# A change to a kernel

A Trainium2 kernel in Tile. Each change is traced through the code before it is run; then its result is given, and at the end why.

## The inputs

From the reference program:

~~~python
D_MODEL = 1024
BATCH = 1
SEQ = 512
DEPTH = 2
CHUNK = 64
N_MIXERS = 2
N_CONV_LAYERS = (DEPTH + 1) // 2
N_SSD_LAYERS = DEPTH // 2
N_MOD = 6
EPS = 1e-6
SC_WIDTH = 3
M_EXPAND = 2
M_D_INNER = M_EXPAND * D_MODEL
M_HEAD_DIM = 64
M_N_HEADS = M_D_INNER // M_HEAD_DIM
M_N_GROUPS = 8
M_HEADS_PER_GROUP = M_N_HEADS // M_N_GROUPS
M_D_STATE = 128
M_CONV_WIDTH = 4
M_CONV_DIM = M_D_INNER + 2 * M_N_GROUPS * M_D_STATE
M_IN_DIM = M_D_INNER + M_CONV_DIM + M_N_HEADS
SSD_CHUNK = CHUNK
D_FF = -(-8 * D_MODEL // (3 * 256)) * 256
kernel_name = "hybrid_shortconv_ssd_streaming_trunk"
_drawn_inputs = setup_inputs
def setup_inputs(seed: int = 0) -> dict:
    key = jax.random.key(seed)
    ks = jax.random.split(key, 20)
    f32 = jnp.float32
    nrm = lambda k, shape, scale: jax.random.normal(k, shape, f32) * scale
    dt_init = jnp.exp(jax.random.uniform(ks[11], (N_SSD_LAYERS, M_N_HEADS), f32,
                                         np.log(1e-3), np.log(1e-1)))
    return {
        "x": nrm(ks[0], (BATCH, SEQ, D_MODEL), 1.0),
        "c": nrm(ks[1], (BATCH, D_MODEL), 1.0),
        "ada_w": nrm(ks[2], (D_MODEL, DEPTH * N_MOD * D_MODEL), 0.5 * D_MODEL ** -0.5),
        "ada_b": nrm(ks[3], (DEPTH * N_MOD * D_MODEL,), 0.02),
        "norm_g": 1.0 + nrm(ks[4], (DEPTH, 4, D_MODEL), 0.02),
        "a_w_in": nrm(ks[5], (N_CONV_LAYERS, D_MODEL, 3 * D_MODEL), D_MODEL ** -0.5),
        "a_conv_w": nrm(ks[6], (N_CONV_LAYERS, SC_WIDTH, D_MODEL), SC_WIDTH ** -0.5),
        "a_w_out": nrm(ks[7], (N_CONV_LAYERS, D_MODEL, D_MODEL), D_MODEL ** -0.5),
        "m_w_in": nrm(ks[8], (N_SSD_LAYERS, D_MODEL, M_IN_DIM), D_MODEL ** -0.5),
        "m_conv_w": nrm(ks[9], (N_SSD_LAYERS, M_CONV_WIDTH, M_CONV_DIM), M_CONV_WIDTH ** -0.5),
        "m_conv_b": nrm(ks[10], (N_SSD_LAYERS, M_CONV_DIM), 0.02),
        "m_dt_bias": dt_init + jnp.log(-jnp.expm1(-dt_init)),
        "m_a_log": jnp.log(jax.random.uniform(ks[12], (N_SSD_LAYERS, M_N_HEADS), f32, 1.0, 16.0)),
        "m_d": 1.0 + nrm(ks[13], (N_SSD_LAYERS, M_N_HEADS), 0.1),
        "m_norm_g": 1.0 + nrm(ks[14], (N_SSD_LAYERS, M_D_INNER), 0.02),
        "m_w_out": nrm(ks[15], (N_SSD_LAYERS, M_D_INNER, D_MODEL), M_D_INNER ** -0.5),
        "f_w_in": nrm(ks[16], (DEPTH, D_MODEL, 2 * D_FF), D_MODEL ** -0.5),
        "f_w_out": nrm(ks[17], (DEPTH, D_FF, D_MODEL), D_FF ** -0.5),
    }
def setup_inputs(seed=0):
    import zlib
    import numpy as np
    out = dict(_drawn_inputs(seed))
    spreads = {}
    factors = {'norm_g': 2.715, 'm_conv_b': 8.0, 'm_d': 28.264, 'm_norm_g': 42.831}
    for name, (base, spread) in spreads.items():
        noise = np.random.default_rng([zlib.crc32(name.encode()), seed]).standard_normal(out[name].shape)
        drawn = base * np.exp(spread * noise) if base else spread * noise
        out[name] = __import__('jax').numpy.asarray(drawn.astype(out[name].dtype))
    for name, factor in factors.items():
        out[name] = (out[name] * factor).astype(out[name].dtype)
    return out
~~~

## The kernel

This version passes the check below. Parts that the changes do not touch are left out, as marked.

~~~python
from contextlib import ExitStack
import concourse.bass as bass
import concourse.tile as tile
from concourse import mybir
from concourse.masks import make_identity, make_upper_triangular
from concourse._compat import with_exitstack
F32 = mybir.dt.float32
F32R = mybir.dt.float32r
AF = mybir.ActivationFunctionType
ALU = mybir.AluOpType
AX = mybir.AxisListType
PSUM = bass.MemoryType.PSUM
DRAM = bass.MemoryType.DRAM
P = 128
T = 512
D = 1024
KD = D // P
DFF = 2816
NF = DFF // P
DIN = 2048
NH = 32
# ... lines 22 to 26 left out
HALVES = (slice(0, 256), slice(256, 512))
FULL = slice(0, 512)
MUL, ADD, SUB = ALU.mult, ALU.add, ALU.subtract
NS = 16
# ... lines 31 to 39 left out
):
    nc = tc.nc
    dma = nc.sync.dma_start
# ... lines 43 to 50 left out
    hp = ctx.enter_context(tc.tile_pool(name="hp", bufs=1))
    def mm_ps(name):
        return ps.tile([P, T], F32, tag="mm", name=name, bufs=4)
    def aux_ps(name, shape=(P, T)):
# ... lines 55 to 70 left out
    csil = consts.tile([P, KD], F32, name="csil")
# ... lines 72 to 79 left out
    def turned(rws, cls, n):
        pt = aux_ps("ptr")
        pe.transpose(pt[:, :n], rws[:n, :], ident[:n, :n])
        dve.tensor_copy(cls, pt[:, :n])
    def other_vectors(stage):
# ... lines 85 to 90 left out
        yield
        dve.tensor_copy(d_rows, d16.unsqueeze(2).to_broadcast([16, 2, HD]))
        yield
# ... lines 94 to 97 left out
        yield
# ... lines 99 to 102 left out
    def ada_madd(acc, w, k):
        if k == 0:
            dve.tensor_scalar(acc, w, csil[:, 0:1], None, MUL)
        else:
            dve.scalar_tensor_tensor(acc, w, csil[:, k:k + 1], acc, MUL, ADD)
    ada_p = []
    def make_four(four):
        pool.tensor_tensor(four[:, 0:64], ident[:, 0:64], ident[:, 64:128], ADD)
        pool.tensor_tensor(four[:, 64:96], four[:, 0:32], four[:, 32:64], ADD)
        for c0 in (0, 32, 96):
            pool.tensor_copy(four[:, c0:c0 + 32], four[:, 64:96])
    def ada_fold(acc, dst):
        dve.tensor_reduce(dst, acc.rearrange("p (b r) -> p b r", r=32), axis=AX.X, op=ADD, apply_transpose=True)
    def ada_fin(col0, part, bank=aux_ps):
        q = col0 // P
        pt = bank("ada_ps")
        pe.matmul(pt[:, :32], four, part, start=True, stop=True)
        yield
        for b in range(4):
            r = slice(b * 32, (b + 1) * 32)
            dve.tensor_tensor(mods[r, q:q + KD], pt[r, :32].rearrange("p (q b) -> p q b", b=4)[:, :, b],
                              adab[r, q:q + KD], ADD)
        s, r = divmod(q, 24)
        kind = r // 8
        if kind == 1:
            dve.scalar_tensor_tensor(acol[:, s * 8:s * 8 + KD], mods[:, q:q + KD], 1.0, ncol(s, 0, 0, KD), ADD, MUL)
        elif kind == 2:
            dve.tensor_mul(gcol[:, s * 8:s * 8 + KD], mods[:, q:q + KD], ncol(s, 1, 0, KD))
        yield
# ... lines 132 to 135 left out
    def ada_stage(j0, n, stage):
        res = []
        for b in range(2):
            c0 = b * D + j0 * P
            parts = []
            for q in range(n):
                st = stage()
                rows = slice(q * D // n, (q + 1) * D // n)
                dma(st, ada_w[rows, c0:c0 + n * P].rearrange("(k p) f -> p k f", p=P))
                parts.append(st)
# ... lines 146 to 152 stand in the diff
        for b in range(2):
            if b and j == 0:
                yield
            n = KD // len(staged[b])
            for k in range(KD):
# ... lines 158 to 161 left out
        yield
        act.copy(acc.rearrange("p a b -> p (a b)"), pa[:, :256])
        yield
        for b in range(2):
            pe.transpose(pa[:, 256 + b * P:256 + (b + 1) * P], acc[:, b, :], ident)
        yield
        sums = small(2)
        dve.tensor_reduce(sums, pa[:, 256:512].rearrange("p (b g r) -> p b g r", b=2, r=32)[:, :, :, 0],
                          axis=AX.X, op=ADD)
        dve.tensor_add(m2, sums, b2)
        dve.scalar_tensor_tensor(acol[:, j:j + 1], mods[:, 8 + j:9 + j], 1.0, ncol(0, 0, j), ADD, MUL)
        yield
    def split_w(src, dst, nk):
        act.copy(dst[:, 0, :nk, :], src)
        dve.tensor_tensor(dst[:, 1, :nk, :], src, dst[:, 0, :nk, :].bitcast(F32), SUB)
    def load_w(srcs, nk=KD, k0=0, later=None):
        st = wst_p.tile([P, 8, 256], F32, tag="wst", name="wst")
        o = 0
        for m, c0, n in srcs:
            dma(st[:, :nk, o:o + n], m[k0 * P:(k0 + nk) * P, c0:c0 + n].rearrange("(k p) f -> p k f", p=P))
            o += n
        res = []
        for b in range(o // P):
# ... lines 185 to 188 left out
            else:
                later.append((lambda sw=sw, w=w: act.copy(w[:, 0, :nk, :], sw),
                              lambda sw=sw, w=w: dve.tensor_tensor(w[:, 1, :nk, :], sw,
                                                                   w[:, 0, :nk, :].bitcast(F32), SUB)))
            res.append(w)
        return res
    def load_wo(m, hf, k0, nk, later=None, stage=None):
        src = m[k0 * P:(k0 + nk) * P, hf * T:(hf + 1) * T].rearrange("(k p) f -> p k f", p=P)
        if stage is None:
            st = wst_p.tile([P, 4, T], F32, tag="wst", name="wsto")
            dma(st[:, :nk, :], src)
        res = []
        for k in range(0, nk, 2):
# ... lines 202 to 204 left out
            else:
                sk = stage()
                dma(sk, src[:, k:k + 2, :])
# ... lines 208 to 211 left out
            res += [(k0 + k, w, 0), (k0 + k + 1, w, 1)]
        return res
    def load_lead(srcs, tile4, later=None):
        st = wst_p.tile([P, 8, 256], F32, tag="wst", name="wst")
        o = 0
        for m, c0, n in srcs:
            dma(st[:, :, o:o + n], m[:, c0:c0 + n].rearrange("(k p) f -> p k f", p=P))
# ... lines 219 to 223 left out
        for b in range(o // P):
            parts = [tile4([P, 2, 4, P], F32R, "whl4") for _ in range(2)]
            for i, w in enumerate(parts):
# ... lines 227 to 299 left out
""".split()
    LATE = 3
    def out_begin(s, w, get_act, K, gg, xn_tile, first, lead, after, stage=None, ys=None, held=None):
        ys = [None, None] if ys is None else ys
        held = {} if held is None else held
        mk = (mm_ps, aux_ps) if first == "mm" else (aux_ps, mm_ps)
        def mm_tiles(hf, ks, tiles, get=get_act):
# ... lines 307 to 329 left out
        class Boundary:
# ... lines 331 to 423 left out
            def lo(self, hi, j):
# ... lines 425 to 438 left out
            def run(self, step):
# ... lines 440 to 442 left out
                do = getattr(self, kind + ("_" if kind in ("yg", "xn", "u") else ""))
# ... lines 444 to 464 left out
        for part in (first, second):
# ... lines 466 to 471 left out
    class Units:
        FACTORS = {"P1": ("X", 0, "A"), "P2": ("X", 4, "B"), "P3": ("S", 0, "C"), "P4": ("Z", 4, "A"),
# ... lines 474 to 479 left out
        def cols(self, u, f, kh=None):
            c0 = u % 2 * DFF + (4 + u // 2 * 2 + f) * P
# ... lines 482 to 516 left out
        def moving(self, q, k, hl):
            if q in ("P1", "P2"):
                return self.h[k + (4 if q == "P2" else 0)][:, hl, HALVES[0]]
            if q == "P3":
                return self.h[4 + k][:, hl, HALVES[1]]
            i = ("P5", "P6", "P7", "P4").index(q)
            return self.tq[i // 2][:, i % 2, hl, k, :]
        def product(self, u, q):
            kind, k0, r = self.FACTORS[q]
            if q in self.FIRST:
                self.banks[r, u] = (aux_ps if r == "B" else mm_ps)(f"s{r}")
            dst, w = self.banks[r, u][:, HALVES[0]], self.wts[kind, u]
            for k in range(4):
                for i, (wl, al) in enumerate(((0, 0), (0, 1), (1, 0))):
                    pe.matmul(dst, w[:, wl, k0 + k, :], self.moving(q, k, al), skip_group_check=True,
# ... lines 532 to 536 left out
        def keep(self, u, r, f, part):
            act.copy(self.out_of(u, f)[:, part], self.banks[r, u][:, HALVES[0]])
        def c11(self, u):
            o, lo = self.out_of(u, 0), HALVES[0]
            dve.tensor_add(o[:, lo], self.banks["B", u][:, lo], o[:, lo])
        def c12(self, u):
            o, f, (lo, hi) = self.out_of(u, 0), 4 + u // 2 * 2, HALVES
            dve.tensor_add(o[:, hi], self.banks["C", u][:, lo], o[:, hi])
# ... lines 545 to 549 left out
        def c22(self, u):
            o, (lo, hi) = self.out_of(u, 1), HALVES
            dve.scalar_tensor_tensor(o[:, hi], self.banks["A", u][:, lo], -1.0, o[:, hi], MUL, SUB)
            if u % 2 == 0:
                act.activation(o[:, hi], o[:, hi], AF.Silu)
        def c21(self, u):
            o, f, lo = self.out_of(u, 1), 5 + u // 2 * 2, HALVES[0]
            act.activation(o[:, lo], self.banks["A", u][:, lo], AF.Copy if u % 2 else AF.Silu, scale=-1.0)
# ... lines 558 to 562 left out
    class Values:
        def __init__(self, h, tq, va, vb):
            self.h, self.tq, self.va, self.vb = h, tq, va, vb
            self.half = [slice(2 * b, 2 * b + 2) for b in range(2)]
        def value(self, j):
            dst = self.va[:, j, :] if j < 4 else self.vb[j // 2 - 2][:, j % 2, :]
# ... lines 569 to 571 left out
        def hi(self, i, src, ks=slice(0, 4), sign=1.0):
            act.activation(self.dst(i, ks)[0], src, AF.Copy, scale=sign)
        def lo(self, i, src, ks=slice(0, 4), sign=1.0):
            hi, lo = self.dst(i, ks)
            if sign == 1.0:
                dve.tensor_tensor(lo, src, hi.bitcast(F32), SUB)
            else:
                dve.scalar_tensor_tensor(lo, src, sign, hi.bitcast(F32), MUL, SUB)
        def first(self):
            va, (lo, hi) = self.va, HALVES
            dve.tensor_tensor(va[:, :, lo], va[:, :, lo], va[:, :, hi], SUB)
        def sums(self, b):
# ... lines 584 to 589 stand in the diff
            self.hi(3, vb[:, :, lo], k)
            self.lo(3, vb[:, :, lo], k)
    def whole():
# ... lines 593 to 601 stand in the diff
        sums_p, first_p = ExitStack(), ExitStack()
        gx = ph.enter_context(tc.tile_pool(name="gx", bufs=1, side="right", reuse_waits="tile"))
# ... lines 604 to 609 stand in the diff
        def gg_tile():
            return gx.tile([P, D], F32, tag="gg", name="gg", bufs=1)
        def tile4(shape, dtype, name):
# ... lines 613 to 620 left out
        ss = tmp.tile([P, 4], F32, tag="ss4", name="ss", bufs=1)
        xn = [hp.tile([P, D], F32, tag=f"h{4 + t}", name=f"xn{t}") for t in range(4)]
        lead_src = {}
        xf2s = ([ada_p[0].tile([P, 2, T], F32, tag="ada", name="xf") for _ in range(3)]
                + [gx.tile([P, 2, T], F32, tag="gg", name="xf", bufs=1)])
        def lead_load(kp, step=2):
            st = lead_src[kp] = wst_p.tile([P, 2, 768], F32, tag="wst", name="wst_l")
            for k in range(0, 2, step):
                yield
                for i, c0 in enumerate((D, 2 * D, 0)):
                    dma(st[:, k:k + step, i * 256:(i + 1) * 256],
                        w_in0[kp * 256 + k * P:kp * 256 + (k + step) * P, c0:c0 + 256]
                        .rearrange("(k p) f -> p k f", p=P))
            yield
# ... lines 635 to 638 left out
        def lead_split(kp, ks, q, part):
            w, src = lead[kp][q], lead_src[kp][:, ks, (slice(0, T), slice(T, 768))[q]]
            if part == 0:
                act.copy(w[:, 0, ks, :], src)
            else:
                dve.tensor_tensor(w[:, 1, ks, :], src, w[:, 0, ks, :].bitcast(F32), SUB)
        def rows_stat(t, cols, eng, acc):
            if eng is act:
                act.activation(xn[t][:, cols], xt[t][:, cols], AF.Square, accum_out=acc)
            else:
                dve.scalar_tensor_tensor(xn[t][:, cols], xt[t][:, cols], 1.0, xt[t][:, cols], MUL, MUL,
                                         accum_out=acc)
# ... lines 651 to 656 left out
        def rows_root(t, acc, bias=eps_t):
            act.activation(ss[:, t:t + 1], acc, AF.Sqrt, bias=bias, scale=1.0 / D)
# ... lines 659 to 661 left out
        def stage_cols(j0, n):
            cols = ada_stage(j0, n, lambda: actp.tile([P, 8 // n, n * P], F32, tag="a", name="ada_st0"))
            staged.extend([(q, cols) for q in range(n)])
        xf = [xf2s[j // 2][:, j % 2, :] for j in range(KD)]
# ... lines 666 to 673 left out
        def busy(dst, n):
            for _ in range(n):
                pe.matmul(dst, ident, ident, start=True, stop=True)
        def ffn_lead(i, tile4):
            w1 = f_w_in[i]
            return [lambda later=None, c0=c0: load_lead([(w1, c0, 256)], tile4, later) for c0 in (0, DFF, 256)]
        def all_of(loads):
            return lambda: [w for load in loads for w in load()]
        def ffn_after(i):
            return lambda: load_w([(f_w_in[i], DFF + 256, 256)])
        with tc.manual_schedule(engines={PE_ENGINE, mybir.EngineType.SP, mybir.EngineType.Activation,
# ... lines 685 to 691 left out
            load = lead_load(0, 1)
# ... lines 693 to 735 left out
            for j in range(KD - 1):
# ... lines 737 to 740 left out
            for j in range(KD - 1):
# ... lines 742 to 744 left out
            def acc_of(i):
                if lead_ps[i] is None:
                    lead_ps[i] = (aux_ps if i < 2 else mm_ps)("li")
                return lead_ps[i]
            def kmm(kk, i, parts):
                k = kk % 2
                w, c0 = (lead[kk // 2][0], i * P) if i < 4 else (lead[kk // 2][1], (i - 4) * P)
                for part in parts:
                    pe.matmul(acc_of(i), w[:, part // 2, k, c0:c0 + P], h[kk][:, part % 2, :],
                              start=(kk, part) == (0, 0), stop=(kk, part) == (KD - 1, 2))
            def step(name):
# ... lines 756 to 758 left out
                elif name == "q7":
                    xtr.append(aux_ps("xtr"))
# ... lines 761 to 763 left out
                    h.extend([hp.tile([P, 2, T], F32R, tag=f"h{j}", name=f"h{j}") for j in range(4, KD)])
# ... lines 765 to 790 left out
                elif name[:2] == "k0" and name[2] in "abc":
                    kmm(0, int(name[3]), ("abc".index(name[2]),))
                else:
                    kk, i = (int(q) for q in i.split("_"))
                    kmm(kk, i, (0, 1, 2))
                    if (kk, i) == (2, 5):
                        dma_s(rows[:24, 3, :], a_conv_w.rearrange("i k (r p) -> (i k r) p", p=P))
                        dma_s(dtb, m_dt_bias.rearrange("i (r p) -> (i r) p", p=1))
                    if (kk, i) == (4, 5):
# ... lines 800 to 806 stand in the diff
                return ada_steps()
            def ada_tile():
# ... lines 809 to 836 stand in the diff
                jp, kind = 2 + p // 3 * 2, (1, 2, 0)[p % 3]
                ws.extend(load_w([(w_in0, kind * D + jp * P, 256)], later=splits))
            def split(k):
# ... lines 840 to 855 left out
            def gate_b(j, psb):
# ... lines 857 to 859 left out
                acts.append(a)
                return lambda: dve.tensor_tensor(a[:, 1, :], u, a[:, 0, :].bitcast(F32), SUB)
            for name in OPENING.split():
                step(name)
            for p in range(2):
                load_pair(p)
            madds = ada_begin(6)
            gate_c(0, lead_ps[0])
            split(0)
            gate_c(1, lead_ps[1])
            gate_v(0, lead_ps[2])
            split(1)
            gate_v(1, lead_ps[3])
# ... lines 873 to 877 left out
            parts = out_begin(0, w_out0, lambda k: acts[k], KD, ggs, xn_tile, "aux", None,
                              ffn_after(0), ada_tile)
            for k in range(18):
# ... lines 881 to 894 left out
                elif i == 5:
                    lows.append(gate_b(jp, tiles[k - 1]))
                split(k + 2)
# ... lines 898 to 904 stand in the diff
                    next(vectors)
                if k in (7, 8, 13, 14):
                    next(fins[k // 13])
# ... lines 908 to 915 left out
            gate_b(KD - 1, tiles[17])()
# ... lines 917 to 919 left out
            next(fins[2])
# ... lines 921 to 923 left out
            next(fins[2])
            ops = next(parts[1])
            lead, todo = ffn_lead(0, tile4), [[] for _ in range(5)]
            ws0 = lead[0](todo[0])
            tail = [load_wo(w_out0, 0, KD - 2, 2, todo[3], ada_tile)]
            ws0 += lead[1](todo[1])
            tail.append(load_wo(w_out0, 1, KD - 4, 4, todo[4], ada_tile))
# ... lines 931 to 936 left out
        ffp = ph.enter_context(tc.tile_pool(name="ffp", bufs=1, reuse_waits="tile"))
        st_p = ExitStack()
        sa = st_p.enter_context(tc.tile_pool(name="sa", bufs=1, reuse_waits="tile"))
        s_first = [ffp.tile([P, 2, 4, P], F32R, tag="ffx", name="wss")]
        tq = [ffp.tile([P, 2, 2, 4, 256], F32R, tag="ffa", name="tq0")]
        s_first.append(ffp.tile([P, 2, 4, P], F32R, tag="ffy", name="wss"))
        tq.append(sa.tile([P, 2, 2, 4, 256], F32R, tag="wxa", name="tq1"))
        sums_w = sa.tile([P, 2, 2, 4, P], F32, tag="wxb", name="sg")
        s1t = sa.tile([P, NS // 2, 256], F32, tag="s1t", name="s1t")
        raw = [sa.tile([P, 4, T], F32, tag=f"raw{q}", name=f"raw{q}") for q in (3, 2, 1, 0)][::-1]
# ... lines 947 to 959 left out
        def xn_lead():
            xn = xns.pop(0)
            return xn[:, 0, :], xn[:, 1, :]
        ssd_lead = [lambda later, srcs=srcs: load_lead([(wm_in, c0, n) for c0, n in srcs], tile4l, later)
# ... lines 964 to 968 left out
        ys, held, bank = [[None] * 4, [None] * 4], {}, {}
        def load_pair(p):
            ws.extend(load_w([(f_w_in[0], p % 2 * DFF + (4 + p // 2 * 2) * P, 256)], later=splits))
# ... lines 972 to 974 left out
        def a_(name, p, n=1):
            if name == "s1":
                return s1t[:, p:p + n, :]
            q, o = divmod(2 * p, 4)
            v = raw[q][:, o:o + 2 * n, :].rearrange("p (i c) t -> p i c t", c=2)
            return v[:, :, int(name[2]) - 1, HALVES[int(name[1]) - 1]]
# ... lines 981 to 1005 left out
        def sums(n):
            for _ in range(n):
                have = len(fins)
                next(madds, None)
                if len(fins) > have:
                    todo.append(ada_end(have))
# ... lines 1012 to 1037 left out
        at = {item: q for q, item in enumerate(seq)}
# ... lines 1039 to 1042 left out
        def plain_load(hf, k0, src):
            dma(src, w2[k0 * P:(k0 + 2) * P, hf * T:(hf + 1) * T].rearrange("(k p) f -> p k f", p=P))
            return src
        def w_prep(item):
# ... lines 1047 to 1050 left out
            (i, p), _ = tiles_s[item[1]]
# ... lines 1052 to 1056 left out
            for sl, src in todo_w:
                act.copy(w[:, 0, sl, :], src)
                dve.tensor_tensor(w[:, 1, sl, :], src, w[:, 0, sl, :].bitcast(F32), SUB)
        def a_prep(item):
# ... lines 1061 to 1063 left out
            (i, p), _ = tiles_s[item[1]]
            src = a_(PRODUCTS[i][2], p, 2)
            act.copy(a[:, 0], src)
            dve.tensor_tensor(a[:, 1], src, a[:, 0].bitcast(F32), SUB)
            if i == 0:
                dve.tensor_tensor(a_("a11", p, 2), a_("s1", p, 2), a_("a11", p, 2), SUB)
            elif i == 1:
                dve.tensor_add(a_("a12", p, 2), a_("a12", p, 2), a_("a11", p, 2))
        def product(item):
            for sub in range(2):
                for q, (i, p) in enumerate(tiles_s[item[1]]):
                    r = PRODUCTS[i][0]
                    if (r, sub) not in bank:
                        bank[r, sub] = (aux_ps if r in "AB" else mm_ps)(f"c{r}")
# ... lines 1078 to 1083 left out
                    for k, (wl, al) in enumerate(((0, 0), (1, 0), (0, 1))):
                        pe.matmul(bank[r, sub], a[:, al, q, tk], w[:, wl, q, :], start=first and k == 0,
                                  stop=False, skip_group_check=True)
        def behind(q):
            for t in range(2):
# ... lines 1089 to 1094 left out
                elif q == at["s", 5 * per - 1]:
                    dve.tensor_tensor(held[1, t], held[1, t], bank["A", t], SUB)
# ... lines 1097 to 1099 left out
            for p in range(n_s):
# ... lines 1101 to 1104 left out
                if q == 9 + p:
                    dve.tensor_tensor(b_("b11", p), b_("b22", p), b_("b11", p), SUB)
        with tc.manual_schedule(engines={PE_ENGINE, mybir.EngineType.SP, mybir.EngineType.Activation,
                                         mybir.EngineType.DVE, mybir.EngineType.Pool}):
            part_of = Units(f_w_in[0], h, tq, sums_w, s_tile, lambda f: raw[f // 4][:, f % 4, :], gates,
                            raw_done, UN1)
# ... lines 1111 to 1118 stand in the diff
                vs.value(j)
            vs.first()
            vs.hi(0, va[:, :, lo_])
            rest(2)
            vs.value(4)
            vs.value(5)
            vs.lo(0, va[:, :, lo_])
            rest(1)
            vs.value(6)
            vs.value(7)
            for b in range(2):
                vs.sums(b)
            gate(1, lead_ps[1])
            rest(3)
            for b, k in enumerate(vs.half):
                vs.hi(1, vs.vb[b][:, :, hi_], k, -1.0)
                vs.lo(1, vs.vb[b][:, :, hi_], k, -1.0)
            rest(4)
            gate(2, lead_ps[4])
            vs.hi(2, va[:, :, hi_])
            vs.lo(2, va[:, :, hi_])
# ... lines 1140 to 1142 left out
            rest(5)
            gate(3, lead_ps[5])
            acc = [in_chunk(more[0], h)]
# ... lines 1146 to 1158 stand in the diff
            un, fu, pp = part_of, 4 + UN1, UN1 + 2
            for u in range(UN1):
                v = u - 1
# ... lines 1162 to 1165 left out
                    more_n = load_w([(f_w_in[0], (fu + 1) * P, P), (f_w_in[0], DFF + fu * P, P)], later=splits)
                for step in todo:
                    next(step, None)
# ... lines 1169 to 1176 stand in the diff
                    un.product(v, "P7")
                un.keep(u, "A", 0, lo_)
                un.product(u, "P5")
                if u:
                    un.c22(v)
                low_parts(1)
                un.product(u, "P2")
                un.keep(u, "C", 1, hi_)
# ... lines 1185 to 1191 stand in the diff
                    un.sum_s(u + 1)
                un.product(u, "P6")
                if u:
# ... lines 1195 to 1199 left out
                else:
                    un.split_y(u + 1)
                un.product(u, "P3")
# ... lines 1203 to 1209 stand in the diff
            un.c12(u)
            for op in splits[3]:
# ... lines 1212 to 1225 stand in the diff
            for op in splits[5]:
                op()
            up(fu, tiles[2])
            sums(2)
            tiles.append(in_chunk(more_n[2], h))
# ... lines 1231 to 1237 stand in the diff
            tiles = {2 + 2 * UN1 + 3: tiles[3]}
            last = 2 * NF - 7
            k0 = 2 + 2 * UN1 + 4
            ws = {k0 + i: w for i, w in enumerate(ws[2:])}
            splits = {k0 + i: op for i, op in enumerate(splits[5:])}
# ... lines 1243 to 1248 left out
            for k in range(k0, last + 1):
                if k % 2 == 0 and k + 4 <= last:
                    load_pair_at(k + 4)
                if k in (k0, k0 + 4, k0 + 8):
                    x_load((k - k0) // 4)
# ... lines 1254 to 1260 left out
                    gate(4 + 2 * q + j, tiles[k - 1])
                else:
                    up(2 + 2 * q + j, tiles[k - 1])
# ... lines 1264 to 1270 stand in the diff
                    assert next(madds, 0) == 0 and not ada_sets and not quarters
                    sums_p.close()
                    ph.enter_context(tc.tile_pool(name="gap", bufs=1, side="right", reuse_waits="tile")).tile(
                        [P, 216], F32, tag="gap", name="gap")
                    ao_p.append(ph.enter_context(tc.tile_pool(name="aop", bufs=3, side="right", reuse_waits="tile")))
                    ao_p[0].tile([P, 2, 2, 256], F32R, tag="ao", name="ao")
                    gotp = ph.enter_context(tc.tile_pool(name="gotp", bufs=1, side="right", reuse_waits="tile"))
# ... lines 1278 to 1286 left out
            rows_g = put_gates(2, mm_ps)
# ... lines 1288 to 1296 left out
            def tail_split(i):
                hf, k0 = tails[i]
                w = whl_p.tile([P, 2, 2, T], F32R, tag="whl", name="whlo")
                split_w(plain[hf, k0], w, 2)
                tail_w[hf] += [(k0 + kk, w, kk) for kk in range(2)]
            for q, item in enumerate(seq):
# ... lines 1303 to 1310 left out
                if q == 13:
                    plain[1, NS] = plain_load(1, NS, flat_half(s1t, 0))
                    plain[0, NS] = plain_load(0, NS, flat_half(s1t, 1))
# ... lines 1314 to 1319 left out
                if q == 27:
                    st_p.close()
                    lead_p.append(ph.enter_context(tc.tile_pool(name="leadp", bufs=16, reuse_waits="tile")))
                    xns += [tile4l([P, 2, T], F32, "xn") for _ in range(4)]
                    for load in ssd_lead[:2]:
                        leads += load(lead_ops)
                    for xn, (hf, k0) in zip(xns, tails):
                        plain[hf, k0] = plain_load(hf, k0, xn)
# ... lines 1328 to 1347 left out
    with ExitStack() as ph:
        core = ExitStack()
        yp = ph.enter_context(tc.tile_pool(name="yp", bufs=16, reuse_waits="tile"))
        ysp = ph.enter_context(tc.tile_pool(name="ysp", bufs=5, reuse_waits="tile"))
        sp = core.enter_context(tc.tile_pool(name="sp", bufs=1, reuse_waits="tile"))
# ... lines 1353 to 1360 left out
        def st1(name, bufs=1, shape=(P, T)):
            return sp.tile(list(shape), F32, name=name, tag=name, bufs=bufs)
        def dt_raw(psd):
            raw = t2("raw")[:NH, :]
# ... lines 1365 to 1433 left out
        class Group:
# ... lines 1435 to 1564 left out
            def split_sq(self):
                self.sqs = ysp.tile([P, 2, T], F32R, tag="ys", name="sqs")
                hi, lo = self.sqs[:, 0, :], self.sqs[:, 1, :]
                act.copy(hi, self.accg)
                dve.tensor_tensor(lo, self.accg, hi.bitcast(F32), SUB)
            def sums(self):
                self.ssg = aux_ps("ssg")
                if self.g == NG - 1:
                    pe.matmul(self.ssg, ones, self.accg, start=True, stop=True)
                else:
                    for i in range(2):
                        pe.matmul(self.ssg, ones_r, self.sqs[:, i, :], start=i == 0, stop=i == 1)
# ... lines 1577 to 1603 left out
        with tc.manual_schedule(engines={PE_ENGINE, mybir.EngineType.Activation, mybir.EngineType.DVE}):
# ... lines 1605 to 1608 left out
            raw = dt_raw(lead_ps[0])
# ... lines 1610 to 1768 left out
        with tc.manual_schedule(engines={PE_ENGINE}):
            next(parts[1])
            core.close()
            bp.append(ph.enter_context(tc.tile_pool(name="bp", bufs=13, reuse_waits="tile")))
            gg2.append(make_gg(2, lambda: tile4b([P, D], F32, "gg")))
            begun = out_finish(parts)
    with ExitStack() as ph:
        fo = ph.enter_context(tc.tile_pool(name="fo", bufs=3, reuse_waits="tile"))
        fb = ph.enter_context(tc.tile_pool(name="fb", bufs=1, reuse_waits="tile"))
        h, lead_ps, rest, more = begun
        w1, w2 = f_w_in[1], f_w_out[1]
        NP = NF // 2
# ... lines 1781 to 1783 left out
        raw = fb.tile([P, NF, T], F32, tag="raw", name="raw")
        s1t = fb.tile([P, NP, 256], F32, tag="s1t", name="s1t")
# ... lines 1786 to 1828 left out
        def up(f, pst):
            dve.tensor_mul(raw[:, f, :], pst, gates[f])
            raw_done(f)
        UN = 16
        part_of = Units(w1, h, tq, sums_w, lambda u: fo.tile([P, 2, 4, P], F32R, tag="ao", name="wss"),
                        lambda f: raw[:, f, :], gates, raw_done, UN)
# ... lines 1835 to 1847 left out
        def w_prep(n):
            w = whl_p.tile([P, 2, 2, T], F32R, tag="whl", name="whlo")
            part = parts[n]
            us = {unit_of[p] for _, p in part}
            if len(us) == 1 and len(part) == 2:
                todo = [(slice(0, 2), b_(us.pop(), PRODUCTS[part[0][0]][1]))]
            else:
                todo = [(slice(q, q + 1), b_(unit_of[p], PRODUCTS[i][1])[:, units[unit_of[p]].index(p):][:, :1])
                        for q, (i, p) in enumerate(part)]
            for sl, srcw in todo:
                act.copy(w[:, 0, sl, :], srcw)
                dve.tensor_tensor(w[:, 1, sl, :], srcw, w[:, 0, sl, :].bitcast(F32), SUB)
            w_of[n] = w
        def a_prep(n):
            a = fo.tile([P, 2, 2, 256], F32R, tag="ao", name="ao")
            part = parts[n]
            if len(part) == 2 and part[0][0] == part[1][0] and part[1][1] == part[0][1] + 1:
                todo = [(slice(0, 2), part[0], 2)]
            else:
                todo = [(slice(q, q + 1), st, 1) for q, st in enumerate(part)]
            for sl, (i, p), m in todo:
                srca = a_(PRODUCTS[i][2], p, m)
                act.copy(a[:, 0, sl, :], srca)
                dve.tensor_tensor(a[:, 1, sl, :], srca, a[:, 0, sl, :].bitcast(F32), SUB)
            for _, (i, p), m in todo:
                if i == 0:
                    dve.tensor_tensor(a_("a11", p, m), a_("s1", p, m), a_("a11", p, m), SUB)
# ... lines 1875 to 1878 left out
        def products(tiles):
            for sub in range(2):
                for n in tiles:
                    for q, (i, p) in enumerate(parts[n]):
                        r = PRODUCTS[i][0]
                        if r not in bank:
                            bank[r] = [(mm_ps if r == "C" else aux_ps)(f"c{r}{t}") for t in range(2)]
# ... lines 1886 to 1888 left out
                        for k, (hl, al) in enumerate(((0, 0), (1, 0), (0, 1))):
                            pe.matmul(bank[r][sub], a[:, al, q, tk], w[:, hl, q, :],
                                      start=first and k == 0, stop=last and k == 2, skip_group_check=True)
        with tc.manual_schedule(engines={PE_ENGINE, mybir.EngineType.SP, mybir.EngineType.Activation,
# ... lines 1893 to 1895 left out
            def t3(p):
                i = unit_of[p]
                q = units[i].index(p)
                dve.tensor_tensor(b_(i, "b11", q), b_(i, "b22", q), b_(i, "b11", q), SUB)
            def t2_(i):
                add_(b_(i, "b22"), b_(i, "b12"))
            def t4(i):
                add_(b_(i, "b21"), b_(i, "b22"))
# ... lines 1904 to 1932 stand in the diff
            value, t_four, (LO, HI) = vs.value, vs.four, HALVES
            rest(0)
            gate(0, lead_ps[0])
            for j in range(4):
                value(j)
            vs.first()
            vs.hi(0, va[:, :, LO])
# ... lines 1940 to 1942 left out
            vs.lo(0, va[:, :, LO])
# ... lines 1944 to 1946 left out
            for b, k in enumerate(vs.half):
                vs.sums(b)
                vs.hi(1, vb[b][:, :, HI], k, -1.0)
            gate(1, lead_ps[1])
            vs.hi(2, va[:, :, HI])
            rest(3)
            for b, k in enumerate(vs.half):
                vs.lo(1, vb[b][:, :, HI], k, -1.0)
            vs.lo(2, va[:, :, HI])
# ... lines 1956 to 1962 left out
            acc = in_chunk(more[0], h)
# ... lines 1964 to 1969 left out
            up(2, acc)
            t_four(0)
            late = gate_late()
            for u in range(UN):
# ... lines 1974 to 1977 left out
                elif last:
                    tail = []
                    n12 = load_w([(w1, 21 * P, P), (w1, DFF + 20 * P, P)], later=tail)
# ... lines 1981 to 1986 stand in the diff
                split_x(u + 1)
                if u:
                    product(v, "P7")
# ... lines 1990 to 1994 left out
                product(u, "P2")
                keep(u, "C", 1, HI)
# ... lines 1997 to 2003 stand in the diff
                    sum_s(u + 1)
                product(u, "P6")
# ... lines 2006 to 2053 left out
            ht = [hp.tile([P, 1, D], F32, tag=f"h{j}", name=f"w2h{j}") for j in range(KD)]
            for i in range(5, len(units)):
                rows_of[i] = (ht[2 * (i - 5)], ht[2 * (i - 5) + 1])
            late = range(5, len(units))
            for i in late:
# ... lines 2059 to 2061 left out
            for i in late:
                w2_load(i, "b21")
            for i in (1, 3, 4, *late):
# ... lines 2065 to 2070 left out
            st = [{"s2": small(2), "s1": small(1), "b1": small(1)} for _ in range(4)]
# ... lines 2072 to 2075 left out
            def square(t, part, src):
                act.activation(spare["junk"], src, AF.Square, accum_out=st[t]["s2"][:, part:part + 1])
# ... lines 2078 to 2185 left out
~~~

## The check

Each version is built for the chip and then run in the instruction-level simulator with its race detector on. The run must end, and the outputs must be finite and agree with the reference within bounds. A version can fail by a data race, a semaphore race, a deadlock, NaN or inf, wrong values, a read of memory that it has not written, or a refusal by the build. The simulator fills memory that was never written with NaN and refuses most reads of bytes that still belong to an earlier tile. Tile gives a tile its slot at its first write; tiles of one tag take their slots in the order in which the code first writes them, while other ready work may be reordered; a deadlock over slots is found when the kernel is built. The race detector takes semaphore waits and drains, with what follows from them, as order. Queue order serves between TensorE's matmuls and transposes, except in the row-tile case below; on another engine it does not order a compute instruction's write after an earlier compute instruction's read, whatever the distance. It also counts as data races, when nothing orders them, two engines on one PSUM bank and 32-partition quadrant, reads included; two matmuls from different row tiles of one tiling mode into one bank and quadrant; and two Pool instructions in which different Q7 cores both read or both write the same 16 partitions, the cores being counted from each operand's start partition. A wait on an engine's compute instruction covers its earlier compute instructions. Most reads of SBUF or PSUM bytes last written under another tensor's name are refused, padding included.

## Change 1, to the kernel above

~~~diff
--- before.py
+++ after.py
@@ -146,7 +146,7 @@
             res.append(parts)
         return res
     def ada_first(j, i, staged, cpad):
-        acc = ada_p[0].tile([P, 2, P], F32, tag="acc", name="ada0", bufs=2)
+        acc = ada_acc[:, j % 2 * 256:j % 2 * 256 + 256].rearrange("p (a b) -> p a b", b=P)
         m2 = mods[:, 0:16].rearrange("p (a b) -> p a b", b=8)[:, :, j]
         b2 = adab[:, 0:16].rearrange("p (a b) -> p a b", b=8)[:, :, j]
         pa = aux_ps("ada_pe")
@@ -584,6 +584,13 @@
             va, vb, k, (lo, hi) = self.va, self.vb[b], self.half[b], HALVES
             dve.tensor_tensor(va[:, k, hi], vb[:, :, hi], va[:, k, hi], SUB)
             dve.tensor_add(vb[:, :, hi], vb[:, :, hi], va[:, k, lo])
+        def fours(self):
+            lo, hi = HALVES
+            for vb in self.vb:
+                dve.tensor_tensor(vb[:, :, lo], vb[:, :, hi], vb[:, :, lo], SUB)
+            for do in (self.hi, self.lo):
+                for vb, k in zip(self.vb, self.half):
+                    do(3, vb[:, :, lo], k)
         def four(self, b):
             vb, k, (lo, hi) = self.vb[b], self.half[b], HALVES
             dve.tensor_tensor(vb[:, :, lo], vb[:, :, hi], vb[:, :, lo], SUB)
@@ -593,9 +600,7 @@
         return whl_p.tile([P, 2, 8, P], F32R, tag="whl", name="whl")
     def flat2(ap):
         return ap.rearrange("p k f -> p (k f)")
-    ada_sets = []
-    for q0 in (16, 0 + 24, 8 + 24, 16 + 24, 48, 56, 64, 72, 80):
-        ada_sets += [q0 * P, q0 * P + 512]
+    ada_sets = [q0 * P for q0 in (16, 24, 32, 40, 48, 56, 64, 72, 80)]
     w_in0, w_out0 = a_w_in[0], a_w_out[0]
     wm_in, wm_out = m_w_in[0], m_w_out[0]
     with ExitStack() as ph:
@@ -604,6 +609,7 @@
         ada_p.append(sums_p.enter_context(tc.tile_pool(name="adap", bufs=3, side="right", reuse_waits="tile")))
         actp = first_p.enter_context(tc.tile_pool(name="actp", bufs=22, reuse_waits="tile"))
         four = gx.tile([P, P], F32, tag="four", name="four", bufs=1)
+        ada_acc = ada_p[0].tile([P, D], F32, tag="acc", name="ada_acc", bufs=1)
         make_four(four)
         def act_tile(name):
             return actp.tile([P, 2, T], F32R, tag="a", name=name)
@@ -800,7 +806,7 @@
                         turned(rows[:24, 3, :], acw, 24)
             quarters, ada_st, fins = [], [], []
             def ada_begin(n):
-                quarters.extend((c0, kh) for c0 in ada_sets[:n] for kh in range(4))
+                quarters.extend((c0, k) for c0 in ada_sets[:n] for k in range(KD))
                 del ada_sets[:n]
                 for _ in range(3):
                     ada_load()
@@ -809,28 +815,20 @@
                 return ada_p[0].tile([P, 2, 512], F32, tag="ada", name="ada_st")
             def ada_load():
                 if quarters:
-                    c0, kh = quarters.pop(0)
+                    c0, k = quarters.pop(0)
                     st = ada_tile()
-                    dma(st, ada_w[kh * 256:(kh + 1) * 256, c0:c0 + 512].rearrange("(k p) f -> p k f", p=P))
-                    ada_st.append((c0, kh, st))
+                    dma(st.rearrange("p a b -> p (a b)"), ada_w[k * P:(k + 1) * P, c0:c0 + D])
+                    ada_st.append((c0, k, st))
             def ada_steps():
-                n = 0
                 while ada_st:
-                    c0, kh, st = ada_st.pop(0)
-                    if kh == 0:
-                        acc = ada_p[0].tile([P, 512], F32, tag="acc", name="ada_acc", bufs=2)
-                        if n % 2 == 0:
-                            part = gx.tile([P, 32], F32, tag="fold", name="fold", bufs=2)
-                    for k in range(2):
-                        ada_madd(acc, st[:, k, :], kh * 2 + k)
-                        if k:
-                            ada_load()
-                            if kh == 3:
-                                ada_fold(acc, part[:, n % 2 * 16:n % 2 * 16 + 16])
-                                if n % 2:
-                                    fins.append(ada_fin(c0 - 512, part, mm_ps if len(fins) == 2 else aux_ps))
-                                n += 1
-                        yield
+                    c0, k, st = ada_st.pop(0)
+                    ada_madd(ada_acc, st.rearrange("p a b -> p (a b)"), k)
+                    ada_load()
+                    if k == KD - 1:
+                        part = gx.tile([P, 32], F32, tag="fold", name="fold", bufs=2)
+                        ada_fold(ada_acc, part)
+                        fins.append(ada_fin(c0, part, mm_ps if len(fins) == 2 else aux_ps))
+                    yield
             splits, ws, acts, us, ggs = [], [], [], {}, []
             t0 = {}
             def load_pair(p):
@@ -898,7 +896,7 @@
                 for low in lows:
                     low()
                 lows = []
-                for _ in range((3, 4, 3, 2, 2, 2)[i]):
+                for _ in range((2, 2, 1, 1, 1, 1)[i]):
                     next(madds)
                 if k == 6:
                     vectors = other_vectors(actp.tile([P, 8, P], F32, tag="a", name="rows2"))
@@ -1111,8 +1109,8 @@
             va = wst_p.tile([P, 4, T], F32, tag="wst", name="va")
             vs = Values(h, tq, va, [raw[1][:, 2 * b:2 * b + 2, :] for b in range(2)])
             lo_, hi_ = HALVES
+            madds = ada_begin(6)
             part_of.fetch(0)
-            madds = ada_begin(12)
             rest(0)
             gate(0, lead_ps[0])
             for j in range(4):
@@ -1146,13 +1144,11 @@
             up(0, lead_ps[2])
             part_of.split_y(0)
             up(1, lead_ps[3])
-            sums(1)
             acc.append(in_chunk(more[1], h))
             part_of.sum_s(0)
             part_of.split_s(0)
+            vs.fours()
             up(2, acc[0])
-            vs.four(0)
-            sums(2)
             finish = out_begin(1, w2, lambda k: acts[k], NF, ggs, xn_lead, "aux", None,
                                lambda: load_w([(wm_in, P, P)]), ys=ys, held=held)[2]
             plain_tiles = finish(())
@@ -1169,8 +1165,8 @@
                 un.product(u, "P1")
                 if u:
                     un.c12(v)
+                    sums(1)
                 else:
-                    vs.four(1)
                     up(3, acc[1])
                 un.split_x(u + 1)
                 if u:
@@ -1185,7 +1181,6 @@
                 if u:
                     un.product(v, "P4")
                 un.c11(u)
-                sums(1)
                 un.split_z(u)
                 if not end:
                     un.sum_y(u + 1)
@@ -1203,7 +1198,6 @@
                 un.keep(u, "A", 0, hi_)
                 if not end:
                     un.split_s(u + 1)
-                sums(1)
             u = UN1 - 1
             load_pair(pp)
             tiles = [in_chunk(un.wts["X", UN1], h)]
@@ -1212,14 +1206,14 @@
                 op()
             un.product(u, "P7")
             gate(fu, tiles[0])
-            sums(2)
+            sums(1)
             tiles.append(in_chunk(more_n[0], h))
             un.c22(u)
             for op in splits[4]:
                 op()
             un.product(u, "P4")
             gate(fu + 1, tiles[1])
-            sums(3)
+            sums(2)
             load_pair(pp + 1)
             tiles.append(in_chunk(more_n[1], h))
             un.c21(u)
@@ -1231,7 +1225,7 @@
             for op in splits[6]:
                 op()
             low_parts(1)
-            sums(4)
+            sums(2)
             wx01 = sa.tile([P, 2, 2, 2, T], F32, tag="wxa", name="w2x")
             wx += [wx01[:, 0], wx01[:, 1], sa.tile([P, 2, 2, T], F32, tag="wxb", name="w2x")]
             low_parts()
@@ -1264,7 +1258,7 @@
                 for op in splits.get(k + 2, ()):
                     op()
                 low_parts()
-                sums(3 if j == 3 else 4)
+                sums(3 if k == k0 + 6 else 2)
                 if k == 2 * NF - 12:
                     ggs.append(make_gg(1, gg_tile))
                 if k == last - 1:
@@ -1904,29 +1898,23 @@
             va = wst_p.tile([P, 4, T], F32, tag="wst", name="va")
             vb = [fo.tile([P, 2, T], F32, tag="ao", name="vb") for _ in range(2)]
             fetch(0)
-            four = s1t[:, 8, 0:P]
+            four = s1t[:, 6, 0:P]
             make_four(four)
             def gate_late():
-                st = [raw[:, 18 + 2 * b:20 + 2 * b, :] for b in range(2)]
-                acc = s1t[:, 9:11, :].rearrange("p a b -> p (a b)")
-                part = s1t[:, 8, P:P + 32]
-                quarter = [(n, kh) for n in range(2) for kh in range(4)]
-                def load(i):
-                    if i < len(quarter):
-                        n, kh = quarter[i]
-                        c0 = 88 * P + n * T
-                        dma(st[i % 2], ada_w[kh * 256:(kh + 1) * 256, c0:c0 + T].rearrange("(k p) f -> p k f", p=P))
+                st = [raw[:, 18 + 2 * b:20 + 2 * b, :].rearrange("p a b -> p (a b)") for b in range(2)]
+                acc = s1t[:, 7:11, :].rearrange("p a b -> p (a b)")
+                part = s1t[:, 6, P:P + 32]
+                def load(k):
+                    if k < KD:
+                        dma(st[k % 2], ada_w[k * P:(k + 1) * P, 88 * P:96 * P])
                 load(0)
-                yield
                 load(1)
-                for i, (n, kh) in enumerate(quarter):
+                for k in range(KD):
+                    ada_madd(acc, st[k % 2], k)
+                    load(k + 2)
+                    if k == KD - 1:
+                        ada_fold(acc, part)
                     yield
-                    for k in range(2):
-                        ada_madd(acc, st[i % 2][:, k, :], kh * 2 + k)
-                    load(i + 2)
-                    if kh == 3:
-                        ada_fold(acc, part[:, n * 16:n * 16 + 16])
-                yield
                 yield from ada_fin(88 * P, part)
                 yield from put_gates(3)
             vs = Values(h, tq, va, vb)
@@ -1981,6 +1969,7 @@
                 product(u, "P1")
                 if u:
                     c12(v)
+                    next(late, None)
                 else:
                     t_four(1)
                     up(3, acc2)
@@ -1997,7 +1986,6 @@
                 if u:
                     product(v, "P4")
                 c11(u)
-                next(late, None)
                 split_z(u)
                 if not last:
                     sum_y(u + 1)
~~~

### Trace

1. The diff, hunk by hunk.
 - `ada_first`: `acc` becomes a 256-column view of a shared `ada_acc`.
 - `Values.fours` is added: both low sums, then `hi`/`lo` for index 3.
 - `ada_sets`: 18 half sets of 512 columns become 9 full sets of 1024.
 - `ada_acc`: tag `acc`, `[P, D]` F32, bufs=1, in `adap`.
 - `ada_begin`/`ada_load`/`ada_steps`: one 128-row by 1024-column load per step, tag `ada` (bufs=3), one `ada_fold` per set.
 - Phase 1 trip counts: `(3, 4, 3, 2, 2, 2)` becomes `(2, 2, 1, 1, 1, 1)`.
 - Phase 2: `ada_begin(12)` becomes `ada_begin(6)` and moves ahead of `part_of.fetch(0)`; the `sums` counts change; `fours` replaces `four(0)`, `four(1)`.
 - Last phase: `gate_late` uses `s1t` rows 6 to 10 and full-width loads; its `next(late, None)` moves behind `c12`.

2. `ada_first` view. j % 2 selects columns 0:256 or 256:512, rearranged to [P, 2, 128]. The later `act.copy(acc.rearrange("p a b -> p (a b)"), ...)` is 256 wide, which fits `pa[:, :256]`. The bytes are written under the name `ada_acc` and read under it. Space in tag `acc` was 2 x 512 x 4 = 4096 bytes and is now 1 x 1024 x 4 = 4096 bytes. No growth.

3. Fold shapes. `acc.rearrange("p (b r) -> p b r", r=32)` on 1024 columns gives b = 32, matching `part` [P, 32]. Before, two 16-column folds filled the same 32 columns in the same order, so `ada_fin`'s `(q b)` reading with b=4 is unchanged. k = 0 overwrites `ada_acc` through `tensor_scalar`, so nothing carries over from the previous set. The fold of the previous set precedes that overwrite on DVE, and Tile tracks that dependence. Indices of `csil` run k = 0..7, as KD = 8. This closes.

4. Do the counts in phase 1 fit the loads? Old: `ada_begin(6)` took 6 half sets, that is 6 x 4 = 24 loads, two yields each, 48 steps. The loop over 18 trips used (3+4+3+2+2+2) x 3 = 48 if each of the six trip positions recurs three times. So the old generator was exactly used up at the end of phase 1: `ada_st` and `quarters` empty, three fins made, and `fins[2]` used.
 New: the call in phase 1 is still `madds = ada_begin(6)`; no hunk touches it. It now takes 6 full sets: 6 x 8 = 48 loads, 48 steps. The loop takes (2+2+1+1+1+1) x 3 = 24 steps. That gives three fins, so `fins[2]` exists, but the generator stops half way.

5. State at that stop, by hand. `ada_begin` issues 3 loads: `ada_st` holds 3, `quarters` 45. Step 1: pop (set 0, k=0), madd, `ada_load()`: `ada_st` is 3 again, `quarters` 44. Each step keeps 3 in `ada_st`. At step 24: 24 popped, 27 loaded, `quarters` holds 21, `ada_st` holds 3 loaded tiles of set 3 (k = 0, 1, 2). No madd of them has been written into the program. All three slots of tag `ada` (bufs=3) belong to these tiles.

6. Who needs the next `ada` slot? One later request, still in phase 1: `tail = [load_wo(w_out0, 0, KD - 2, 2, todo[3], ada_tile)]`. `load_wo` with `stage` does `sk = stage()` then `dma(sk, src[:, k:k + 2, :])`. `ada_tile` returns `ada_p[0].tile([P, 2, 512], F32, tag="ada", ...)`. This is a further live tile of a three-slot tag. Its first write waits for the release of the set 3, k = 0 tile, which is its last reader: `ada_madd(ada_acc, st..., 0)`, emitted only at a later `next(madds)`. In the old code `ada_st` was empty here, so the slots were free once their madds had run. `out_begin(..., ada_tile)` also stages through the same tag; where it does so is left out.

7. Is there a `next(madds)` between? The printed lines after the loop show `next(fins[2])`, `next(parts[1])`, the loads and a left-out stretch. The old generator was exhausted by its 48 steps, and a bare `next(madds)` there would then have raised StopIteration in the passing code. So the next printed advance is phase 2's `sums`, which uses the generator rebound by `madds = ada_begin(6)`.

8. Could the slots free in phase 2? `ada_begin(6)` there takes `ada_sets[:6]`, which has only 3 left, extends `quarters` to 21 + 24 = 45, and calls `ada_load()` three times. Each allocates another `ada` tile while the three old ones sit unread in `ada_st`. These DMAs stand on the SP queue ahead of `part_of.fetch(0)`, and SP is among the manually scheduled engines, so its order is as written. The first `sums(1)` comes at u = 1, behind `un.c12(v)` and the matmuls of u = 0, whose weights come from `part_of.fetch(0)`. So SP waits for the madd; the fetch waits behind SP; the products wait for the fetch; DVE's `c11`/`c12` wait for the products; and the madd stands behind them on DVE. That is a closed cycle.

9. Does phase 1 close a cycle sooner? The `w_out0` tail's split reads `sk` and is queued through `todo[3]`; the exact running lines are left out, but the tail belongs to the first output product, whose result feeds phase 2. Its DMA waits for a madd written later than all of that. This is again a cycle.

10. Remaining places. `fours`: it does per half the same subtraction and `hi`/`lo` with index 3 as `four`, all after `sums(b)` produced `vb` high columns; values equal. `gate_late`: `s1t[:, 7:11, :]` is 4 x 256 = 1024 columns, with NP = 11 rows; row 6 holds `four` (128) and `part` (32). Loads k = 8, 9 are skipped by `k < KD`. Steps: 8 yields, then two of `ada_fin`, then `put_gates`; 15 nexts are given by u = 1..15 plus whatever left-out lines drain. When `s1t` row 6 is otherwise first written is left out. The total of madds, 24 + 48 = 72 = 9 x 8, agrees, so the values would be right if the slots were.

11. Forecast. The riskiest place is the unchanged phase 1 `ada_begin(6)`, which now queues twice the work that its 24 steps consume and holds all three `ada` slots over later requests. The wait cycle stands on every schedule, since the queues are fixed by order of writing, and a slot deadlock is found at the build. Nothing else found comes before it.

Verdict before the run: it deadlocks (chance of passing: 5 in 100).

### Result

The version deadlocked.

~~~text
DeadlockException: Deadlock detected!
Tile ada_st_1519 (needed by I-1520, InstDMACopy from kernel.py::207) is waiting for a slot of tag 'ada' of pool 'adap' (bufs=3); all of that tag's slots are held by ada_st_1364, ada_st_1412, ada_st_1446.
If the tiles on a line above must be live at the same time, raise bufs= for their tag or give some of them another tag.
  line 2169, in kernel: with _tile.TileContext(nc) as tc:
~~~

## Trying a fix

Steps 4 to 6 found it. `ada_st_1519`, written by the `dma(sk, ...)` of `load_wo`, waits while `ada_st_1364`, `ada_st_1412` and `ada_st_1446` hold all three `ada` slots. Phase 1 must queue three full sets, 24 loads for its 24 steps.

~~~diff
--- before.py
+++ after.py
@@ -862,5 +862,5 @@
             for p in range(2):
                 load_pair(p)
-            madds = ada_begin(6)
+            madds = ada_begin(3)
             gate_c(0, lead_ps[0])
             split(0)
~~~

With three sets, the 24 steps read every staged tile before the `w_out0` tail asks for a slot, and three `fins` exist. Six sets remain for the 48 steps of phase 2. The left-out value of `UN1` decides whether its `sums` calls reach 48 before the assert, and the early loads ahead of `part_of.fetch(0)` or the shared `ada_acc` may hide a second fault. The matching set totals make a pass likely. Chance of passing: 85 in 100.

The patched version passed the check.

The run confirms the build, its slot order and the values in the simulator; the patched version was not run on a chip. It also passed the closing assert on `madds`, `ada_sets` and `quarters`, so the phase 2 `sums` calls suffice. The tries' 24 steps assume the left-out value of `i` recurs three times. The patch cures the fault for the check, adds no order and keeps the full-width sets.

## Why change 1 failed

The rule that decides the case comes from Tile and the message: a slot is given to a new tile only when every use of the tile that holds it is done. Before the change, `ada_begin(6)` meant six half sets, whose steps the phase 1 loop used up if `i` recurs as step 4 assumes. No loaded tile was then left unread when `load_wo` asked `ada_tile` for a slot.

On a chip. The build stops while the instructions are being ordered, so no program exists and nothing reaches a chip.

The trace in hindsight. The forecast was right, and steps 4 to 6 decided it.

Step 10 leaves one balance open: the 15 nexts given by u = 1..15 cover the 10 yields of the folds and `ada_fin`, but the yields of `put_gates` come on top and its body is left out. The patched version passed with that part unchanged.

Steps 7 and 9 rested partly on left-out lines, and step 8's longer cycle through `part_of.fetch(0)` was not needed. The message settles the tag, the pool, the three holders and the requesting line, but not which queue closes the cycle. It also does not name the caller of `load_wo`: the printed `tail` load fits, but `out_begin` is given `ada_tile` too, and the lines where it stages through it are left out. Either request needs a slot that the unread tiles hold.

To carry over. When a change redefines the unit of work that a generator queues, recount every call that starts it against the steps taken from it, and check whether tiles left loaded but unread hold slots of a tag that other code also uses.
